# A change to a kernel

A Trainium2 kernel in raw Bass for eight cores. Each change is traced through the code before it is run; then its result is given, and at the end why.

## The inputs

From the reference program:

~~~python
D_MODEL = 1024
BATCH = 8
SEQ = 2048
DEPTH = 1
MEM_LEN = 256
ATT_HEADS = 8
ATT_KV_HEADS = 2
ATT_HEAD_DIM = 64
ATT_WIDTH = ATT_HEADS * ATT_HEAD_DIM
ATT_KV_WIDTH = ATT_KV_HEADS * ATT_HEAD_DIM
WINDOW = 128
ATT_BLOCK = 128
ROPE_THETA = 500000.0
ROPE_DIM = ATT_HEAD_DIM // 4
HG_HEADS = 4
HG_DIM = 128
HG_WIDTH = HG_HEADS * HG_DIM
HG_CHUNK = 64
MIX_WIDTH = ATT_WIDTH + HG_WIDTH
IN_COLS = ATT_WIDTH + 2 * ATT_KV_WIDTH + 4 * HG_WIDTH
X_HEADS = 4
X_HEAD_DIM = D_MODEL // X_HEADS
FFN_HIDDEN = -(-8 * D_MODEL // (3 * 256)) * 256
RMS_EPS = 1e-6
def setup_inputs(seed: int = 0) -> dict:
    key = jax.random.key(seed)
    ks = jax.random.split(key, 20)
    f32 = jnp.float32
    def w(k, shape, fan_in):
        return jax.random.normal(k, shape, f32) * (fan_in ** -0.5)
    def gain(k, shape):
        return 1.0 + 0.02 * jax.random.normal(k, shape, f32)
    x = jax.random.normal(ks[0], (BATCH, SEQ, D_MODEL), f32)
    mem = jax.random.normal(ks[1], (BATCH, MEM_LEN, D_MODEL), f32)
    offset = jax.random.randint(ks[2], (BATCH, 1), 0, 4096, dtype=jnp.int32)
    positions = offset + jnp.arange(SEQ, dtype=jnp.int32)[None, :]
    return {
        'x': x,
        'mem': mem,
        'positions': positions,
        'norm_mix': gain(ks[3], (DEPTH, D_MODEL)),
        'w_in': w(ks[4], (DEPTH, D_MODEL, IN_COLS), D_MODEL),
        'att_sinks': 0.5 * jax.random.normal(ks[5], (DEPTH, ATT_HEADS), f32),
        'att_out_gain': gain(ks[6], (DEPTH, ATT_WIDTH)),
        'hg_lb_logits': 0.5 * jax.random.normal(ks[7], (DEPTH + 1, HG_WIDTH), f32),
        'hg_out_gain': gain(ks[8], (DEPTH, HG_WIDTH)),
        'w_out': w(ks[9], (DEPTH, MIX_WIDTH, D_MODEL), MIX_WIDTH),
        'norm_xattn': gain(ks[10], (DEPTH, D_MODEL)),
        'norm_mem': gain(ks[11], (DEPTH, D_MODEL)),
        'w_xq': w(ks[12], (DEPTH, D_MODEL, D_MODEL), D_MODEL),
        'w_xkv': w(ks[13], (DEPTH, D_MODEL, 2 * D_MODEL), D_MODEL),
        'w_xo': w(ks[14], (DEPTH, D_MODEL, D_MODEL), D_MODEL),
        'norm_ffn': gain(ks[15], (DEPTH, D_MODEL)),
        'w_gate_up': w(ks[16], (DEPTH, D_MODEL, 2 * FFN_HIDDEN), D_MODEL),
        'w_down': w(ks[17], (DEPTH, FFN_HIDDEN, D_MODEL), FFN_HIDDEN),
        'norm_final': gain(ks[18], (D_MODEL,)),
    }
~~~

## The kernel

This version passes the check below. Parts that the changes do not touch are left out, as marked.

~~~python
import numpy as np
import concourse.bass as bass
import concourse.mybir as mybir
from concourse.bass_utils import run_bass_kernel_spmd
F32 = mybir.dt.float32
BF16 = mybir.dt.bfloat16
I32 = mybir.dt.int32
AF = mybir.ActivationFunctionType
ALU = mybir.AluOpType
S = 2048
DM = 1024
G = 512
# ... lines 13 to 51 left out
    def tick(self, key=None):
        self.n += 1
        if key is not None:
            self.log[key] = self.n
        return self.sem, self.step
    def at(self, key):
        return self.sem, self.log.get(key, 0) * self.step
# ... lines 59 to 62 left out
        self.before = None
# ... lines 64 to 67 left out
    def take(self, key, after=None):
        after, self.before = after or self.before, key
# ... lines 70 to 72 left out
    def back(self, key, tally):
        self.log["back", key] = (tally.name, tally.n)
# ... lines 75 to 88 left out
def _alloc(nc):
    M = Mem()
    M.xT = nc.dram_tensor("xT", [DM, S], F32, kind="ExternalInput").ap()
    M.memT = nc.dram_tensor("memT", [DM, MEM], F32, kind="ExternalInput").ap()
    M.pos = nc.dram_tensor("pos", [128, S], I32, kind="ExternalInput").ap()
    M.wu = nc.dram_tensor("wu", [NU, 128, 1024], F32, kind="ExternalInput").ap()
    M.prm = nc.dram_tensor("prm", [128, NPRM], F32, kind="ExternalInput").ap()
    M.cst = nc.dram_tensor("cst", [128, 6 * 128], F32, kind="ExternalInput").ap()
    M.yT = nc.dram_tensor("yT", [DM, S], F32, kind="ExternalOutput").ap()
    M.kvs = nc.dram_tensor("kvs", [128, 16 * MEM], BF16).ap()
    M.yv = M.yT.rearrange("(c p) t -> p c t", p=128)
    M.xv = M.xT.rearrange("(c p) t -> p c t", p=128)
    M.mv = M.memT.rearrange("(c p) t -> p c t", p=128)
    base = (nc.sbuf_base + 63) // 64 * 64
    def at(name, off, shape, dt):
        return nc.alloc_sbuf_tensor_at(name, shape, dt, offset=base + off)
# ... lines 105 to 115 left out
    M.X = [at("X%d" % g, O_X + 16384 * g, [128, 8, G], F32) for g in range(NGRP)]
    M.W = at("W", O_W, [128, NSLOT, 1024], BF16)
    M.H1 = [at("H1%d" % i, O_H1 + 8192 * i, [128, 8, G], BF16) for i in range(2)]
    M.ATT = [at("ATT%d" % i, O_MIX + 4096 * i, [128, 4, G], BF16) for i in range(2)]
    M.REC = [at("REC%d" % i, O_MIX + 8192 + 4096 * i, [128, 4, G], BF16) for i in range(2)]
    M.QA = at("QA", O_QKV, [128, 4, G], BF16)
    M.KA = at("KA", O_QKV + 4096, [128, 2, G], BF16)
    M.VA = at("VA", O_QKV + 6144, [128, 8, 128], BF16)
    new = run(O_X + 3 * 16384, O_W)
    M.COS = new("COS", [128, G], F32)
    M.SIN = new("SIN", [128, G], F32)
    M.T1 = new("T1", [128, G], F32)
    M.T2 = new("T2", [128, G], F32)
    M.PT = [new("PT%d" % i, [128, G], BF16) for i in range(4)]
    M.E = [new("E%d" % i, [128, G], BF16) for i in range(2)]
    M.QC = [new("QC%d" % i, [128, G], BF16) for i in range(2)]
    new = run(O_HG, nc.sbuf_usable_end - base)
    M.TH = [new("TH%d" % i, [128, G], F32) for i in range(2)]
    M.SQ = [new("SQ%d" % i, [128, G], F32) for i in range(2)]
    M.LG = [new("LG%d" % i, [128, G], F32) for i in range(2)]
    M.EN = [new("EN%d" % i, [128, G], F32) for i in range(2)]
    M.RO = [new("RO%d" % i, [128, G], F32) for i in range(2)]
    M.SG = [new("SG%d" % i, [128, G], F32) for i in range(2)]
    M.VR = [new("VR%d" % i, [128, G], BF16) for i in range(2)]
    M.QT = [new("QT%d" % i, [128, G], BF16) for i in range(2)]
    M.KT = [new("KT%d" % i, [128, G], BF16) for i in range(2)]
    M.KD = [new("KD%d" % i, [128, G], BF16) for i in range(2)]
    M.ST = [new("ST%d" % i, [128, 128], F32) for i in range(4)]
    M.SC = [new("SC%d" % i, [128, 128], F32) for i in range(4)]
    M.SGB = [new("SGB%d" % i, [128, 7, 128], BF16) for i in range(2)]
    M.SGC = [new("SGC%d" % i, [128, 128], BF16) for i in range(4)]
    M.AT = [new("AT%d" % i, [128, 2, G], F32) for i in range(2)]
    M.RA = new("RA", [128, 256], F32)
    assert 2 * O_HTF == 2 * O_HG + 32768
    new = run(O_TAIL, nc.sbuf_usable_end - base)
    M.DEN = new("DEN", [128, G], F32)
    M.NQ = [new("NQ%d" % i, [128, G], BF16) for i in range(2)]
    M.NR = new("NR", [128, G], F32)
    M.CB = new("CB", [128, 6, 128], BF16)
    M.PRM = new("PRM", [128, NPRM], F32)
    M.RST = new("RST", [128, G], BF16)
    M.LBT = new("LBT", [128, 20], F32)
    M.ES = new("ES", [128, 4], F32)
    M.EB = new("EB", [128, 4], F32)
    M.AQ = at("AQ", O_HG + 7 * 2048, [128, 2, G], BF16)
    M.MEMX = at("MEMX", O_X, [128, 8, MEM], F32)
    M.KV = at("KV", O_X, [128, 16, MEM], BF16)
    M.MN = at("MN", O_X + 8192, [128, 8, MEM], BF16)
    M.MQ = at("MQ", O_X + 12288, [128, 8, MEM], BF16)
    M.XVT = at("XVT", O_MIX, [128, 8, MEM], BF16)
    M.XW = at("XW", O_QKV, [128, 2, 1024], BF16)
    M.XE = [[at("XE%d%d" % (i, k), O_QKV + 4096 + 2048 * i + 1024 * k, [128, G], BF16) for k in range(2)] for i in range(2)]
    M.XO = [at("XO%d" % i, O_HG + 8192 * i, [128, 8, G], BF16) for i in range(2)]
    M.HTF = [at("HTF%d" % g, O_HTF + 8192 * g, [128, 8, G], BF16) for g in range(NGRP)]
    M.HID = at("HID", O_H1, [128, 8, S], BF16)
    M.GS = [at("GS%d" % i, O_QKV + 4096 + 2048 * i, [128, G], F32) for i in range(2)]
    M.NQ += [at("NQ%d" % (2 + i), O_TAIL - 2048 + 1024 * i, [128, G], BF16) for i in range(2)]
    M.NQ += [at("NQ%d" % (4 + i), O_QKV + 1024 * i, [128, G], BF16) for i in range(4)]
    M.FQ = [at("FQ%d" % c, O_HTF + 1024 * c, [128, G], BF16) for c in range(8)]
    M.PS = [nc.alloc_psum_tensor("PS%d" % i, [128, G], F32) for i in range(8)]
    M.PST = M.PS[4][:, :].bitcast(BF16)
    M.IDENT = M.CB[:, 0, :]
    M.ONES = M.CB[:, 1, :]
    M.PSW = M.CB[:, 2, :]
    M.MCUR = M.CB[:, 3, :]
    M.MPREV = M.CB[:, 4, :]
    M.MBLK = M.CB[:, 5, :]
# ... lines 183 to 206 left out
    q = [(x, g + 1) for x in QKV]
    return v + q[0:3] + [None] + q[3:7]
def works(hi, s):
    work = slots(hi)[s]
    return work if isinstance(work, list) else [work] if work else []
def ring_units(hi):
    lst = []
    for s in range(10):
        for work in works(hi, s):
            if work[0] == "kv":
                lst += [("kv", 2 * work[1] + k) for k in range(2)]
            elif work[0] == "xa":
                lst += [("xq", work[1] + k) for k in range(2 if work[1] % 2 == 0 else 0)]
            elif work[0] != "hv":
                lst.append(work)
    return lst
def _ring():
    lst = [(x, 0) for x in QKV[0:6]]
    for hi in range(NHALF):
        lst += ring_units(hi)
    return lst + [("wout", 2, m) for m in range(4, 8)] + [("xo", u) for u in range(6)] + [("wout", 3, m) for m in range(8)]
RINGPOS = {key: RING0 + i % 6 for i, key in enumerate(_ring())}
ASLOT = [0, 1, 2, 3, 6, 7, 8, 9]
BSLOT = [4, 5, 10, 11, 12, 13, 14, 15]
def slot_of(key):
    kind = key[0]
    if kind == "hg":
        return 8 * (key[2] // 2) + 2 * KIND[key[1]] + key[2] % 2
    if key in (("xo", 6), ("xo", 7)):
        return NSLOT + key[1] - 6
    if key == ("q3", 0):
        return slot_of(("hg", "g", 3))
    if key in RINGPOS:
        return RINGPOS[key]
    return (RING0 + key[1]) % NSLOT
def held(s):
    return ("hg", {v: k for k, v in KIND.items()}[s // 2 % 4], 2 * (s // 8) + s % 2)
def unit_of(key):
    kind = key[0]
    if kind == "hg":
        return U_HG + 4 * key[2] + {"f": 0, "q": 1, "g": 2, "v": 3}[key[1]]
    if kind in QKV:
        return {"k": U_KA, "v": U_VA, "qr": U_QR, "q0": U_QA, "q1": U_QA + 1, "q2": U_QA + 2, "q3": U_QA + 3}[kind]
    return {"wout": U_WO, "kv": U_KV, "xq": U_XQ, "xo": U_XO, "ffn": U_FFN}[kind] + key[-1]
class Plan:
    def __init__(self, nc, book):
        self.T = {}
# ... lines 254 to 260 stand in the diff
            self.T[name] = Tally(nc, name, book)
        for name in ["in_prm", "in_cst", "in_pos", "in_mem", "out_y", "in_kr", "in_qr0", "in_qr1", "in_qr2", "in_qr3", "out_kv", "in_xk", "in_xv"] + ["in_x0%d" % c for c in range(8)] + ["in_x%s%d" % (s, k) for s in ("1", "0r", "2", "3s", "2r", "3") for k in range(2)]:
            self.T[name] = Tally(nc, name, book, 16)
        for i in range(NSLOT + 2):
            self.T["w%d" % i] = Tally(nc, "w%d" % i, book, 16)
        def bufs(name, n):
            return [Buf("%s%d" % (name, i), book, self.T) for i in range(n)]
        self.ps = bufs("ps", 8)
        self.w = bufs("w", NSLOT + 2)
        self.h1 = bufs("h1", 2)
        self.nq = bufs("nq", 8)
        self.nr = bufs("nr", 1)[0]
        self.th, self.sq, self.lg, self.en = bufs("th", 2), bufs("sq", 2), bufs("lg", 2), bufs("en", 2)
        self.ro, self.sg, self.fq = bufs("ro", 2), bufs("sg", 2), bufs("fq", 8)
        self.vr, self.qt, self.kt, self.kd = bufs("vr", 2), bufs("qt", 2), bufs("kt", 2), bufs("kd", 2)
        self.pt, self.e, self.qc = bufs("pt", 4), bufs("e", 2), bufs("qc", 1)[0]
        self.at, self.ra, self.den = bufs("at", 2), bufs("ra", 1)[0], bufs("den", 1)[0]
        self.att, self.rec = bufs("att", 2), bufs("rec", 2)
        self.qa, self.ka, self.va = bufs("qa", 1)[0], bufs("ka", 2), bufs("va", 2)
        self.xe, self.xo, self.gs = bufs("xe", 4), bufs("xo", 2), bufs("gs", 2)
        self.bufs = (self.ps + self.w + self.h1 + self.nq + [self.nr] + self.th + self.sq + self.lg + self.en + self.ro + self.sg + self.fq
                     + self.vr + self.qt + self.kt + self.kd + self.pt + self.e + [self.qc] + self.at + [self.ra, self.den]
                     + self.att + self.rec + [self.qa] + self.ka + self.va + self.xe + self.xo + self.gs)
        self.bank = {}
        self.turn = 0
    def restart(self):
        for b in self.bufs:
            b.before = None
    def dense(self, key):
        self.bank[key] = self.turn
        self.turn = (self.turn + 1) % 3
        return self.bank[key]
def swa_combos(n):
    return [(kt, gg) for kt in ([1] if n == 0 else [0, 1]) for gg in range(2)]
def hg_bank(i):
    return 5 - i % 2
def hg_obank(i):
    return 5 + i % 2
def hg_sbank(i):
    return 3 + 2 * (i % 2)
def _ffn_order(t):
    n = len(THIRDS[t])
    if t == 0:
        return [(0, 0), (0, 1), (0, 2), (1, 0), (1, 1), (1, 2), (0, 3), (1, 3)] + [(jj, g) for jj in range(2, n) for g in range(NGRP)]
    return [(jj, g) for jj in range(n) for g in range(NGRP)]
FIN = [(0, 0, G), (1, 0, G), (2, 0, G), (3, 0, G // 2), (3, G // 2, G // 2)]
FFN_ORDER = [_ffn_order(t) for t in range(3)]
FFN_BASE = [0, 24, 46]
def pe_program(nc, M, P):
    pe, T, PS = nc.tensor, P.T, P.ps
# ... lines 311 to 331 left out
        if hi in SUMS:
# ... lines 333 to 375 left out
    def swap(x, g):
        src = M.KA[:, g % 2, :] if x == "k" else M.QC[0][:, :]
        pb = P.dense(("swap", x, g))
        pe.wait_ge(*T["act_copy"].at(("qc", x, g)))
# ... lines 380 to 459 left out
    def xo(g, m):
        key = ("xo", g, m)
        pb = P.dense(key)
        if g == 0 and m == 0:
            for h in range(4):
                pe.wait_ge(*T["act_copy"].at(("xb", h, 2)))
# ... lines 466 to 490 left out
                qkv(*work)
    def slot_swap(hi, s):
        for work in works(hi, s):
            if work[0] in ("k", "qr"):
                swap(*work)
    def hg_T(i):
        j = i % 2
        pe.wait_ge(*P.kt[j].full(("kt", i)))
        pe.wait_ge(*PS[4].take(("kdt", i)))
        for q in range(4):
            tr = pe.transpose(out=M.PST[:, q * 128:(q + 1) * 128], in_=M.KT[j][:, q * 128:(q + 1) * 128], identity=IDENT)
        tr.then_inc(*T["pe_hg"].tick())
        PS[4].fill(("kdt", i), T["pe_hg"])
    def hg_U(i):
        j = i % 2
        pe.wait_ge(*P.kd[j].full(("kdt", i)))
        pe.wait_ge(*P.vr[j].full(("v", i)))
        pe.wait_ge(*PS[6].take(("u", i)))
        pe.wait_ge(*PS[7].take(("u", i)))
        for c in range(8):
            q, hf = divmod(c, 2)
            pr = slice(hf * 64, (hf + 1) * 64)
            mm = pe.matmul(M.PS[6 + hf][:, q * 128:(q + 1) * 128], lhsT=M.KD[j][pr, q * 128:(q + 1) * 128],
                           rhs=M.VR[j][pr, q * 128:(q + 1) * 128], start=True, stop=True)
        mm.then_inc(*T["pe_hg"].tick(("u", i)))
        P.kd[j].back(("kdt", i), T["pe_hg"])
    def hg_A(i):
        j, xb = i % 2, hg_bank(i)
        pe.wait_ge(*P.qt[j].full(("qt", i)))
        pe.wait_ge(*PS[xb].take(("a", i)))
        for q in range(4):
            mm = pe.matmul(M.PS[xb][:, q * 128:(q + 1) * 128], lhsT=M.KT[j][:, q * 128:(q + 1) * 128],
                           rhs=M.QT[j][:, q * 128:(q + 1) * 128], start=True, stop=True)
        mm.then_inc(*T["pe_hg"].tick())
        PS[xb].fill(("a", i), T["pe_hg"])
        P.kt[j].back(("kt", i), T["pe_hg"])
    def hg_O(i):
        g, hd = divmod(i, 4)
        j, xb = i % 2, hg_obank(i)
        pe.wait_ge(*P.kt[j].full(("am", i)))
        pe.wait_ge(*PS[xb].take(("o", i)))
        for q in range(4):
            inter = [c for c in (2 * q, 2 * q + 1) if c > 0 or g > 0]
            mm = pe.matmul(M.PS[xb][:, q * 128:(q + 1) * 128], lhsT=M.VR[j][:, q * 128:(q + 1) * 128], rhs=M.KT[j][:, q * 128:(q + 1) * 128],
                           start=True, stop=False)
            for c in inter:
                if c == 0:
                    st = M.SGC[hd][:, :]
# ... lines 539 to 545 stand in the diff
        P.kt[j].back(("am", i), T["pe_hg"])
        P.qt[j].back(("qt", i), T["pe_hg"])
        P.vr[j].back(("v", i), T["pe_hg"])
    def hg_SS(i):
        j, sb = i % 2, hg_sbank(i)
        pe.wait_ge(*P.kd[j].full(("o2", i)))
        pe.wait_ge(*PS[sb].take(("ss", i)))
        pe.matmul(M.PS[sb][:, :], lhsT=ONES, rhs=M.KD[j][:, :], start=True, stop=True).then_inc(*T["pe_hg"].tick())
        PS[sb].fill(("ss", i), T["pe_hg"])
        P.kd[j].back(("o2", i), T["pe_hg"])
    def swa_sc(n, part):
        g, j = divmod(n, 4)
        q0 = j * 128
        for idx in range(2 * part, min(2 * part + 2, len(swa_combos(n)))):
            kt, gg = swa_combos(n)[idx]
            pr = slice(gg * 64, (gg + 1) * 64)
            kb = n - 1 + kt
            if j == 0 and idx == 0:
                pe.wait_ge(*T["in_kr"].at(g))
                for hh in range(4):
                    pe.wait_ge(*T["in_qr%d" % hh].at(g))
            pe.wait_ge(*PS[4 + idx % 2].take(("sc", n, idx)))
            pe.matmul(M.PS[4 + idx % 2][:, :].rearrange("p (a b) -> p a b", a=4), lhsT=M.KA[pr, kb // 4 % 2, (kb % 4) * 128:(kb % 4 + 1) * 128],
                      rhs=M.QA[pr, :, q0:q0 + 128], start=True, stop=True).then_inc(*T["pe_att"].tick())
            PS[4 + idx % 2].fill(("sc", n, idx), T["pe_att"])
        if part == 1 and j == 0 and g > 0:
            P.ka[(g - 1) % 2].back(g - 1, T["pe_att"])
        if part == 1 and j == 3:
            P.qa.back(g, T["pe_att"])
    def swa_av(n):
        g, j = divmod(n, 4)
        if j == 0:
            pe.wait_ge(*P.va[g % 2].full(g))
        pe.wait_ge(*PS[6].take(("so", n)))
        combos = swa_combos(n)
        last = len(combos) // 2 - 1
        for idx, (kt, gg) in enumerate(combos):
            kb = n - 1 + kt
            pe.wait_ge(*P.pt[idx].full(("pt", n, idx)))
            mm = pe.matmul(M.PS[6][gg * 64:(gg + 1) * 64, :], lhsT=M.VA[:, kb % 8, gg * 64:(gg + 1) * 64],
                           rhs=M.PT[idx][:, :], start=idx // 2 == 0, stop=idx // 2 == last)
        mm.then_inc(*T["pe_att"].tick())
        PS[6].fill(("so", n), T["pe_att"])
        if j == 0 and g > 0:
            P.va[(g - 1) % 2].back(g - 1, T["pe_att"])
        pe.wait_ge(*PS[7].take(("den", n)))
        for idx, (kt, gg) in enumerate(combos):
            mm = pe.matmul(M.PS[7][gg * 64:(gg + 1) * 64, :], lhsT=ONES[:, 0:64], rhs=M.PT[idx][:, :], start=idx // 2 == 0, stop=idx // 2 == last)
# ... lines 594 to 659 left out
    def x_scores(n):
        g, h = ITEMS[n]
        for b in range(4 if g == 0 else 0):
            pe.wait_ge(*T["act_copy" if b % 2 == 0 else "dve_copy"].at(("xa", h, b)))
# ... lines 664 to 703 left out
    for hi in range(NHALF):
# ... lines 705 to 804 left out
def act_program(nc, M, P):
    act, T, PS = nc.scalar, P.T, P.ps
    def root(key, pb, buf, dst, ncol, inv_n, after=None):
        act.wait_ge(*PS[pb].full(key))
        act.wait_ge(*buf.take(key, after))
        act.activation(out=dst[:, 0:ncol], in_=M.PS[pb][:, 0:ncol], func=AF.Ln, scale=inv_n, bias=EPS).then_inc(*T["act_r"].tick(("ln", key)))
        PS[pb].back(key, T["act_r"])
        act.wait_ge(*T["act_r"].at(("ln", key)))
        act.activation(out=dst[:, 0:ncol], in_=dst[:, 0:ncol], func=AF.Exp, scale=-0.5).then_inc(*T["act_r"].tick())
        buf.fill(key, T["act_r"])
    def square(tag, g, c, nq, src, ready, ncol=G, after=None):
# ... lines 816 to 818 left out
        act.activation(out=M.NQ[b][:, 0:ncol], in_=src, func=AF.Square).then_inc(*T["act_sq"].tick((tag, g, c)))
        P.nq[b].fill((tag, g, c), T["act_sq"])
# ... lines 821 to 825 left out
        if hi not in SUMS:
# ... lines 827 to 833 left out
    def copy_out(dst, key, pcols=G, src=None):
        pb = P.bank[key]
        act.wait_ge(*PS[pb].full(key))
        act.copy(out=dst, in_=M.PS[pb][:, 0:pcols]).then_inc(*T["act_copy"].tick(key))
        PS[pb].back(key, T["act_copy"])
    def qc_copy(x, g):
        pb = P.bank[x, g]
        if x in ("q0", "q1", "q2", "q3"):
            if x == "q0":
                act.wait_ge(*P.qa.take(g))
            copy_out(M.QA[:, int(x[1]), :], (x, g))
            return
        if x == "k":
            act.wait_ge(*P.ka[g % 2].take(g, g - 2))
            dst = M.KA[:, g % 2, :]
        else:
            dst = M.QC[0][:, :]
            for hh in range(4):
                act.wait_ge(*T["in_qr%d" % hh].at(g - 1))
        act.wait_ge(*PS[pb].full((x, g)))
        act.copy(out=dst, in_=M.PS[pb][:, :]).then_inc(*T["act_copy"].tick(("qc", x, g)))
    def va_copy(g):
        act.wait_ge(*P.va[g % 2].take(g, g - 2))
        copy_out(M.VA[:, 4 * (g % 2):4 * (g % 2) + 4, :].rearrange("p a b -> p (a b)"), ("v", g))
        P.va[g % 2].fill(g, T["act_copy"])
    def sin_tables(g):
        act.wait_ge(*T["dve_ang"].at(("cos", g)))
        act.activation(out=M.SIN[:, :], in_=M.SIN[:, :], func=AF.Sin, scale=M.PRM[:, 57:58]).then_inc(*T["act_sin"].tick())
        act.activation(out=M.COS[:, :], in_=M.COS[:, :], func=AF.Sin, scale=6.283185).then_inc(*T["act_sin"].tick(g))
    def hg_tanh(i):
        j, pb = i % 2, P.bank["hf", i]
        act.wait_ge(*PS[pb].full(("hf", i)))
        act.wait_ge(*P.th[j].take(i))
        act.activation(out=M.TH[j][:, :], in_=M.PS[pb][:, :], func=AF.Tanh, scale=0.5).then_inc(*T["act_gate"].tick(("tanh", i)))
        PS[pb].back(("hf", i), T["act_gate"])
    def hg_silu(kind, i):
        j, pb = i % 2, P.bank["h" + kind, i]
        buf, dst = (P.sq[j], M.SQ[j]) if kind == "q" else (P.sg[j], M.SG[j])
        act.wait_ge(*PS[pb].full(("h" + kind, i)))
        act.wait_ge(*buf.take(i))
        act.activation(out=dst[:, :], in_=M.PS[pb][:, :], func=AF.Silu).then_inc(*T["act_gate"].tick((kind, i)))
        PS[pb].back(("h" + kind, i), T["act_gate"])
        buf.fill(i, T["act_gate"])
    def hg_kdt(i):
        j = i % 2
        act.wait_ge(*PS[4].full(("kdt", i)))
        act.wait_ge(*P.kd[j].take(("kdt", i)))
        act.copy(out=M.KD[j][:, :], in_=M.PST[:, 0:512]).then_inc(*T["act_copy"].tick())
        PS[4].back(("kdt", i), T["act_copy"])
        P.kd[j].fill(("kdt", i), T["act_copy"])
    def hg_key(i):
# ... lines 885 to 890 stand in the diff
        act.wait_ge(*T["dve_state"].at((i - 2, "eb")))
        act.wait_ge(*T["act_gate"].at(("key", i)))
        act.activation(out=M.LG[j][:, :], in_=M.TH[j][:, :], func=AF.Ln, scale=-1.0, bias=1.0).then_inc(*T["act_gate"].tick(("ln", i)))
    def hg_exp(i):
        j = i % 2
        act.wait_ge(*T["dve_scan"].at(("b", i)))
        act.wait_ge(*P.en[j].take(i))
        act.activation(out=M.EN[j][:, :], in_=M.LG[j][:, :], func=AF.Exp, scale=-1.0).then_inc(*T["act_gate"].tick(("r", i)))
        act.activation(out=M.LG[j][:, :], in_=M.LG[j][:, :], func=AF.Exp).then_inc(*T["act_gate"].tick(("p", i)))
    def hg_v(i):
        j = i % 2
        act.wait_ge(*P.vr[j].take(("v", i)))
        copy_out(M.VR[j][:, :], ("hv", i))
        P.vr[j].fill(("v", i), T["act_copy"])
    def hg_o2(i):
        j, xb = i % 2, hg_obank(i)
        act.wait_ge(*PS[xb].full(("o", i)))
        act.wait_ge(*P.kd[j].take(("o2", i)))
        act.activation(out=M.KD[j][:, :], in_=M.PS[xb][:, :], func=AF.Square).then_inc(*T["act_sq"].tick(("o2", i)))
        P.kd[j].fill(("o2", i), T["act_sq"])
    def hg_root(i):
        root(("ss", i), hg_sbank(i), P.ro[i % 2], M.RO[i % 2], G, 1.0 / 128)
    def swa_exp(n, part):
        for idx in range(2 * part, min(2 * part + 2, len(swa_combos(n)))):
            act.wait_ge(*PS[4 + idx % 2].full(("sc", n, idx)))
            act.wait_ge(*P.e[idx % 2].take((n, idx)))
            act.activation(out=M.E[idx % 2][:, :], in_=M.PS[4 + idx % 2][:, :], func=AF.Exp, scale=0.125).then_inc(*T["act_exp"].tick())
            P.e[idx % 2].fill((n, idx), T["act_exp"])
            PS[4 + idx % 2].back(("sc", n, idx), T["act_exp"])
    def swa_den(n):
        act.wait_ge(*PS[7].full(("den", n)))
        act.wait_ge(*P.den.take(n))
        for hh in range(4):
            act.activation(out=M.DEN[:, hh * 128:(hh + 1) * 128], in_=M.PS[7][:, hh * 128:(hh + 1) * 128], func=AF.Ln,
                           bias=M.ES[:, hh:hh + 1]).then_inc(*T["act_r"].tick(("lnden", n)))
        PS[7].back(("den", n), T["act_r"])
        act.wait_ge(*T["act_r"].at(("lnden", n)))
        act.activation(out=M.DEN[:, :], in_=M.DEN[:, :], func=AF.Exp, scale=-1.0).then_inc(*T["act_r"].tick())
        P.den.fill(n, T["act_r"])
    def att_sq(hp):
        act.wait_ge(*P.at[hp % 2].full(hp))
        act.wait_ge(*P.en[1].take(("aq", hp)))
        act.activation(out=M.AQ[:, :, :], in_=M.AT[hp % 2][:, :, :], func=AF.Square).then_inc(*T["act_sq"].tick())
        P.en[1].fill(("aq", hp), T["act_sq"])
    def att_root(hp):
        root(("att", hp), 3, P.ra, M.RA, 256, 1.0 / 512)
    def norm_root(tag, g):
        root((tag, g), 3, P.nr, M.NR, MEM if tag == "mem" else G, 1.0 / DM)
# ... lines 939 to 946 left out
            elif work[0] == "xa":
                xa_copy(work[1])
            elif work[0] != "wout":
                qc_copy(*work)
    def kv_copy(p):
        if p % 2 == 0:
            copy_out(M.KV[:, 2 * p:2 * p + 2, :].rearrange("p a b -> p (a b)"), ("kv", p))
    def xa_copy(p):
        h, b = p // 2, 2 * (p % 2)
        s = ASLOT[2 * b]
        if h == 0:
            for k in range(2):
                act.wait_ge(*P.w[s + k].take("a", held(s + k)))
        pb = P.bank["xa", h, b]
        act.wait_ge(*PS[pb].full(("xa", h, b)))
        act.copy(out=M.W[:, s:s + 2, h * MEM:(h + 1) * MEM], in_=M.PS[pb][:, :].rearrange("p (a b) -> p a b", a=2)).then_inc(*T["act_copy"].tick(("xa", h, b)))
        PS[pb].back(("xa", h, b), T["act_copy"])
    def xb_copy(h):
        for b in (0, 2):
            s = BSLOT[2 * h + b // 2]
            act.wait_ge(*P.w[s].take("b", "xk" if h == 0 else held(s)))
            copy_out(M.W[:, s, 0:512], ("xb", h, b))
    def x_square(tag, g, c):
        first = {("n2", 1): ("n2", 0, 6 + c % 2) if c < 2 else ("n1", 0, c + 4) if c < 4 else None}
        square(tag, g, c, 8, M.X[g][:, c, :], T["dve_x"].at(("wout" if tag == "n2" else "xo", g, c)), after=first.get((tag, g)))
    def x_exp(n):
        for kt in range(2):
            pb = P.bank["xs", n, kt]
            act.wait_ge(*PS[pb].full(("xs", n, kt)))
            act.wait_ge(*P.xe[2 * (n % 2) + kt].take(n))
            act.activation(out=M.XE[n % 2][kt][:, :], in_=M.PS[pb][:, :], func=AF.Exp, scale=1.0 / 16).then_inc(*T["act_exp"].tick())
            PS[pb].back(("xs", n, kt), T["act_exp"])
            P.xe[2 * (n % 2) + kt].fill(n, T["act_exp"])
    def half(hi):
        a, b, c, d = 2 * hi, 2 * hi + 1, 2 * hi - 2, 2 * hi - 1
        n0, n1 = 2 * hi, 2 * hi + 1
        half_squares(hi, [0, 1])
        if hi > 0:
            hg_kdt(c)
        hg_tanh(a)
        hg_tanh(b)
        half_squares(hi, [2])
        hg_key(a)
        hg_silu("q", a)
        half_squares(hi, [3])
        if hi > 0:
            hg_kdt(d)
        hg_key(b)
# ... lines 995 to 1000 stand in the diff
            hg_silu("g", d)
# ... lines 1002 to 1011 stand in the diff
        slot(hi, 1)
        if hi > 0:
            hg_o2(d)
        if hi in SUMS and hi != 1:
            norm_root(*SUMS[hi])
        slot(hi, 2)
        swa_exp(n0, 0)
        slot(hi, 3)
        hg_exp(a)
        swa_exp(n0, 1)
        slot(hi, 4)
        hg_exp(b)
        swa_exp(n1, 0)
        slot(hi, 5)
        swa_den(n0)
        if hi > 0:
            att_root(hi - 1)
        swa_exp(n1, 1)
        slot(hi, 6)
        if hi > 0:
            hg_root(c)
        slot(hi, 7)
        if hi > 0:
            hg_root(d)
        if hi == 1:
            norm_root("mem", 0)
        swa_den(n1)
        slot(hi, 8)
        slot(hi, 9)
    act.wait_ge(*T["dve_set"].at("lb"))
    act.activation(out=M.LBT[:, 0:4], in_=M.LBT[:, 0:4], func=AF.Tanh, scale=0.5).then_inc(*T["act_set"].tick("lb"))
    act.activation(out=M.ES[:, :], in_=M.PRM[:, 58:62], func=AF.Exp).then_inc(*T["act_set"].tick("es"))
    act.activation(out=M.NR[:, 0:1], in_=M.PRM[:, 0:1], func=AF.Ln, scale=0.0, bias=1.0).then_inc(*T["act_set"].tick())
    for c in range(8):
        square("n1", 0, c, 4, M.X[0][:, c, :], x_ready(0, c))
    norm_root("n1", 0)
    sin_tables(0)
    for x in QKV:
        if x == "v":
            va_copy(0)
        else:
            qc_copy(x, 0)
    act.wait_ge(*T["dve_set"].at("lbt"))
    for hi in range(NHALF):
        half(hi)
# ... lines 1057 to 1066 stand in the diff
    att_root(7)
    xb_copy(2)
    hg_root(14)
    xb_copy(3)
    hg_root(15)
    for n in range(NIT):
        if n + 1 < NIT:
            x_exp(n + 1)
        for tag, g, c in XSQ.get(n, [])[0:2]:
            x_square(tag, g, c)
        act.wait_ge(*PS[3].full(("xd", n)))
        act.wait_ge(*P.den.take(("xd", n)))
        act.activation(out=M.DEN[:, :], in_=M.PS[3][:, :], func=AF.Ln).then_inc(*T["act_r"].tick(("lnx", n)))
        PS[3].back(("xd", n), T["act_r"])
        act.wait_ge(*T["act_r"].at(("lnx", n)))
        act.activation(out=M.DEN[:, :], in_=M.DEN[:, :], func=AF.Exp, scale=-1.0).then_inc(*T["act_r"].tick())
        P.den.fill(("xd", n), T["act_r"])
        for tag, g, c in XSQ.get(n, [])[2:]:
            x_square(tag, g, c)
        if n in XSUMS:
            norm_root(*XSUMS[n])
    for c in range(8):
        x_square("n3", 2, c)
    norm_root("n3", 2)
    for c in range(8):
        x_square("n3", 3, c)
    pair = 0
    for t, J in enumerate(THIRDS):
        for jj, g in FFN_ORDER[t]:
            pa = 4 + 2 * (pair % 2)
            act.wait_ge(*PS[pa].full((t, jj, g)))
            act.wait_ge(*P.gs[pair % 2].take((t, jj, g)))
            act.activation(out=M.GS[pair % 2][:, :], in_=M.PS[pa][:, :], func=AF.Silu).then_inc(*T["act_gate"].tick())
            PS[pa].back((t, jj, g), T["act_gate"])
            P.gs[pair % 2].fill((t, jj, g), T["act_gate"])
            pair += 1
            if t == 0 and (jj, g) == (0, 2):
                norm_root("n3", 3)
    def fin_squares(p, cs):
        g, t0, n = FIN[p]
        for c in cs:
            act.wait_ge(*T["dve_x"].at(("fin", p, c)))
            act.wait_ge(*P.fq[c].take((p, c)))
            act.activation(out=M.FQ[c][:, 0:n], in_=M.X[g][:, c, t0:t0 + n], func=AF.Square).then_inc(*T["act_sq"].tick())
            P.fq[c].fill((p, c), T["act_sq"])
    def fin_root(p):
        root(("fin", p), 3, P.nr, M.NR, FIN[p][2], 1.0 / DM)
    for p in range(len(FIN)):
# ... lines 1115 to 1119 left out
def dve_program(nc, M, P):
    dve, T, PS = nc.vector, P.T, P.ps
    GCOL = {"n1": 0, "n2": 8, "mem": 16, "n3": 24, "fin": 32}
    def scaled(tag, g, cs, src, dst, ncol=G):
        if cs[0] == 0:
            dve.wait_ge(*P.nr.full((tag, g)))
        for c in cs:
            col = GCOL[tag] + c
            dve.scalar_tensor_tensor(out=dst[:, c, 0:ncol], in0=src[:, c, 0:ncol], scalar=M.PRM[:, col:col + 1],
                                     in1=M.NR[:, 0:ncol], op0=ALU.mult, op1=ALU.mult).then_inc(*T["dve_h"].tick((tag, c, g)))
# ... lines 1130 to 1133 left out
        if hi not in SUMS:
# ... lines 1135 to 1159 left out
    def tables(g, step):
# ... lines 1161 to 1164 left out
        elif step == 1:
            dve.wait_ge(*t.at((g, 0)))
            dve.tensor_scalar(out=a, in0=a, scalar1=M.PRM[:, 56:57], scalar2=None, op0=ALU.mult).then_inc(*t.tick((g, 1)))
# ... lines 1168 to 1183 left out
        else:
            dve.wait_ge(*t.at((g, 7)))
            dve.tensor_tensor(out=M.COS[:, :], in0=a, in1=M.COS[:, :], op=ALU.subtract).then_inc(*t.tick(("cos", g)))
    def rope(x, g):
        t, pb, sb = T["dve_rope"], P.bank[x, g], P.bank["swap", x, g]
        dve.wait_ge(*T["act_sin"].at(g))
        if x == "qr":
            dve.wait_ge(*t.at(("k", g)))
        dve.wait_ge(*T["act_copy"].at(("qc", x, g)))
        dve.tensor_tensor(out=M.T1[:, :], in0=M.PS[pb][:, :], in1=M.COS[:, :], op=ALU.mult).then_inc(*t.tick())
        PS[pb].back((x, g), t)
        dve.wait_ge(*PS[sb].full(("swap", x, g)))
        dve.tensor_tensor(out=M.T2[:, :], in0=M.PS[sb][:, :], in1=M.SIN[:, :], op=ALU.mult).then_inc(*t.tick(("t2", x, g)))
        PS[sb].back(("swap", x, g), t)
        dve.wait_ge(*t.at(("t2", x, g)))
        if x == "k":
            dve.wait_ge(*T["in_kr"].at(g - 1))
        dve.tensor_tensor(out=M.QC[1 if x == "k" else 0][:, :], in0=M.T1[:, :], in1=M.T2[:, :], op=ALU.add).then_inc(*t.tick((x, g)))
    def add_x(key, g, m):
        pb = P.bank[key]
        dve.wait_ge(*PS[pb].full(key))
        dve.tensor_tensor(out=M.X[g][:, m, :], in0=M.PS[pb][:, :], in1=M.X[g][:, m, :], op=ALU.add).then_inc(*T["dve_x"].tick(key))
        PS[pb].back(key, T["dve_x"])
    def wout(g, m):
        if m == 0 and g != 1:
            for k in range(2):
                dve.wait_ge(*T["in_x%s%d" % ({0: "0r", 2: "2r", 3: "3"}[g], k)].at(0))
        pb = P.bank["wout", g, m]
        dve.wait_ge(*PS[pb].full(("wout", g, m)))
        dve.tensor_tensor(out=M.X[g][:, m, :], in0=M.PS[pb][:, :], in1=M.X[g][:, m, :], op=ALU.add).then_inc(*T["dve_x"].tick(("wout", g, m)))
        PS[pb].back(("wout", g, m), T["dve_x"])
    def hg_am(i):
        j, xb = i % 2, hg_bank(i)
        dve.wait_ge(*PS[xb].full(("a", i)))
        dve.tensor_tensor(out=M.KT[j][:, :].rearrange("p (a b) -> p a b", a=4), in0=M.PS[xb][:, :].rearrange("p (a b) -> p a b", a=4),
                          in1=M.MBLK.unsqueeze(1).broadcast_to([128, 4, 128]), op=ALU.mult).then_inc(*T["dve_mask"].tick())
        PS[xb].back(("a", i), T["dve_mask"])
        P.kt[j].fill(("am", i), T["dve_mask"])
    def hg_rec(i, c0, c1):
        t, j, hd = T["dve_state"], i % 2, i % 4
        for c in range(c0, c1):
            src = M.SC[hd] if c == 0 else M.ST[(c - 1) % 4]
            dst = M.SC[hd] if c == 7 else M.ST[c % 4]
            decay = M.EB[:, hd:hd + 1] if c == 0 else M.LG[j][:, c * 64 - 1:c * 64]
            if c == 0:
                dve.wait_ge(*T["pe_hg"].at(("u", i)))
            else:
                dve.wait_ge(*t.at((i, c - 1)))
# ... lines 1232 to 1240 stand in the diff
            PS[6].back(("u", i), t)
            PS[7].back(("u", i), t)
            dve.tensor_copy(out=M.EB[:, hd:hd + 1], in_=M.LG[j][:, 511:512]).then_inc(*t.tick((i, "eb")))
    def hg_og(i):
        j, xb, hd = i % 2, hg_obank(i), i % 4
        dve.wait_ge(*T["act_sq"].at(("o2", i)))
        dve.wait_ge(*P.sg[j].full(i))
        dve.scalar_tensor_tensor(out=M.SG[j][:, :], in0=M.PS[xb][:, :], scalar=M.PRM[:, 44 + hd:45 + hd], in1=M.SG[j][:, :],
                                 op0=ALU.mult, op1=ALU.mult).then_inc(*T["dve_mix"].tick(("og", i)))
        PS[xb].back(("o", i), T["dve_mix"])
    def hg_out(i):
        g, hd = divmod(i, 4)
        j, t = i % 2, T["dve_mix"]
        dve.wait_ge(*P.ro[j].full(("ss", i)))
        dve.wait_ge(*t.at(("og", i)))
        if hd == 0:
            dve.wait_ge(*P.rec[g % 2].take(g))
        dve.tensor_tensor(out=M.REC[g % 2][:, hd, :], in0=M.SG[j][:, :], in1=M.RO[j][:, :], op=ALU.mult).then_inc(*t.tick(("rec", i)))
        P.ro[j].back(("ss", i), t)
        P.sg[j].back(i, t)
    def hg_gate(i):
        j, t = i % 2, T["dve_gate"]
        dve.wait_ge(*T["act_gate"].at(("p", i)))
        dve.wait_ge(*P.kt[j].take(("kt", i), ("am", i - 2)))
        dve.tensor_tensor(out=M.KT[j][:, :], in0=M.TH[j][:, :], in1=M.EN[j][:, :], op=ALU.mult).then_inc(*t.tick())
        P.kt[j].fill(("kt", i), t)
        P.th[j].back(i, t)
        P.en[j].back(i, t)
        dve.wait_ge(*P.qt[j].take(("qt", i)))
        dve.tensor_tensor(out=M.QT[j][:, :], in0=M.SQ[j][:, :], in1=M.LG[j][:, :], op=ALU.mult).then_inc(*t.tick())
        P.qt[j].fill(("qt", i), t)
        P.sq[j].back(i, t)
    def hg_scan(i):
        j = i % 2
        dve.wait_ge(*T["act_gate"].at(("ln", i)))
        dve.tensor_tensor_scan(out=M.LG[j][:, :], data0=M.RST[:, :], data1=M.LG[j][:, :], initial=0.0, op0=ALU.mult,
                               op1=ALU.add).then_inc(*T["dve_scan"].tick(("b", i)))
    def swa_mask(n, part):
        for idx in range(2 * part, min(2 * part + 2, len(swa_combos(n)))):
            kt, gg = swa_combos(n)[idx]
            msk = M.MCUR if kt == 1 else M.MPREV
            dve.wait_ge(*P.e[idx % 2].full((n, idx)))
            dve.wait_ge(*P.pt[idx].take(("pt", n, idx)))
            dve.tensor_tensor(out=M.PT[idx][:, :].rearrange("p (a b) -> p a b", a=4), in0=M.E[idx % 2][:, :].rearrange("p (a b) -> p a b", a=4),
                              in1=msk.unsqueeze(1).broadcast_to([128, 4, 128]), op=ALU.mult).then_inc(*T["dve_mask"].tick())
            P.e[idx % 2].back((n, idx), T["dve_mask"])
            P.pt[idx].fill(("pt", n, idx), T["dve_mask"])
    def swa_att(n):
# ... lines 1289 to 1292 left out
        dve.tensor_tensor(out=M.AT[hp % 2][:, b, :], in0=M.PS[6][:, :], in1=M.DEN[:, :], op=ALU.mult).then_inc(*T["dve_mix"].tick(("at", n)))
# ... lines 1294 to 1296 left out
    def att_scale(hp, hh):
# ... lines 1298 to 1302 left out
        dve.scalar_tensor_tensor(out=M.ATT[g % 2][:, hh, 256 * k:256 * (k + 1)].rearrange("p (a b) -> p a b", a=2),
                                 in0=M.AT[hp % 2][:, :, hh * 128:(hh + 1) * 128], scalar=M.PRM[:, 40 + hh:41 + hh],
                                 in1=M.RA[:, :].rearrange("p (a b) -> p a b", a=2), op0=ALU.mult, op1=ALU.mult).then_inc(*T["dve_mix"].tick(("att", hh, g)))
# ... lines 1306 to 1385 left out
    dve.wait_ge(*T["act_set"].at("lb"))
    for k, (s1, s2) in enumerate([(0.25, -0.25), (-0.25, 0.25)]):
        dve.tensor_scalar(out=M.LBT[:, 4 * k + 4:4 * k + 8], in0=M.LBT[:, 0:4], scalar1=s1, scalar2=s2, op0=ALU.mult, op1=ALU.add).then_inc(*T["dve_set"].tick("lbt"))
# ... lines 1389 to 1399 left out
    for hi in range(NHALF):
# ... lines 1401 to 1427 left out
    def x_mul(n):
# ... lines 1429 to 1434 left out
        for kt in range(2):
            dve.wait_ge(*P.xe[2 * (n % 2) + kt].full(n))
            dve.tensor_tensor(out=M.XO[g % 2][:, 2 * h + kt, :], in0=M.XE[n % 2][kt][:, :], in1=M.DEN[:, :], op=ALU.mult).then_inc(*T["dve_mix"].tick(("xo", g, 2 * h + kt)))
# ... lines 1438 to 1460 left out
    for t, J in enumerate(THIRDS):
        for k, (jj, g) in enumerate(FFN_ORDER[t]):
            pa = 4 + 2 * (pair % 2)
            dve.wait_ge(*PS[pa + 1].full((t, jj, g)))
            dve.wait_ge(*P.gs[pair % 2].full((t, jj, g)))
            if k == 0:
                dve.wait_ge(*T["pe_proj"].at(("xs", NIT - 1, 1) if t == 0 else ("hid", t - 1, 7, 3)))
            dve.tensor_tensor(out=M.HID[:, jj, g * G:(g + 1) * G], in0=M.PS[pa + 1][:, :], in1=M.GS[pair % 2][:, :],
                              op=ALU.mult).then_inc(*T["dve_mix"].tick(("hid", t, jj, g)))
            PS[pa + 1].back((t, jj, g), T["dve_mix"])
            P.gs[pair % 2].back((t, jj, g), T["dve_mix"])
            pair += 1
            if t == 0 and 2 <= k <= 5:
                scaled("n3", 3, ALL[2 * (k - 2):2 * (k - 1)], M.X[3], M.HTF[3])
        if t < 2:
            for m in range(8):
                for g in range(NGRP):
                    add_x(("hid", t, m, g), g, m)
    def fin_add(p, m):
        g, t0, n = FIN[p]
        key = ("fin", p, m)
        pb = P.bank[key]
        dve.wait_ge(*PS[pb].full(key))
        x = M.X[g][:, m, t0:t0 + n]
        dve.tensor_tensor(out=x, in0=M.PS[pb][:, 0:n], in1=x, op=ALU.add).then_inc(*T["dve_x"].tick(key))
        PS[pb].back(key, T["dve_x"])
    def fin_scaled(p, cs):
        g, t0, n = FIN[p]
        if cs[0] == 0:
            dve.wait_ge(*P.nr.full(("fin", p)))
        for c in cs:
            x = M.X[g][:, c, t0:t0 + n]
            dve.scalar_tensor_tensor(out=x, in0=x, scalar=M.PRM[:, GCOL["fin"] + c:GCOL["fin"] + c + 1], in1=M.NR[:, 0:n],
                                     op0=ALU.mult, op1=ALU.mult).then_inc(*T["dve_h"].tick(("fin", c, p)))
        if cs[-1] == 7:
            P.nr.back(("fin", p), T["dve_h"])
    for p in range(len(FIN)):
        for m in range(8):
            fin_add(p, m)
            if p >= 1 and m >= 4:
                fin_scaled(p - 1, ALL[2 * m - 8:2 * m - 6])
    fin_scaled(len(FIN) - 1, ALL)
def pool_program(nc, M, P):
    pool, T = nc.gpsimd, P.T
    def load(key, after=None):
        s = slot_of(key)
        n = _unit_cols(unit_of(key))
        pool.wait_ge(*P.w[s].take(key, after))
# ... lines 1509 to 1523 stand in the diff
        pool.wait_ge(*T["pe_hg"].at(("o", i)))
        pool.tensor_scalar(out=M.SGC[hd][:, :], in0=M.SC[hd][:, :], scalar1=M.EB[:, hd:hd + 1], scalar2=1.0,
                           op0=ALU.mult, op1=ALU.mult).then_inc(*T["pool_state"].tick((i, 7)))
    def mem_squares():
        pool.wait_ge(*T["in_mem"].at(0))
        for k in range(4):
            pool.tensor_tensor(out=M.MQ[:, 2 * k:2 * k + 2, :], in0=M.MEMX[:, 2 * k:2 * k + 2, :], in1=M.MEMX[:, 2 * k:2 * k + 2, :],
                               op=ALU.mult).then_inc(*T["pool_sq"].tick("mem"))
    def half(hi):
        a, b, c, d = 2 * hi, 2 * hi + 1, 2 * hi - 2, 2 * hi - 1
# ... lines 1534 to 1542 stand in the diff
            hg_carry(c)
            hg_carry(d)
        if hi == 1:
            mem_squares()
        for key in lst[8:]:
            load(key)
    pool.dma_start(out=M.CB[:, :, :].rearrange("p a b -> p (a b)"), in_=M.cst[:, :]).then_inc(*T["in_cst"].tick(0))
    pool.wait_ge(*T["in_x05"].at(0))
    for x in QKV:
        load((x, 0))
    for kind, hd in (("f", 0), ("f", 1), ("q", 0), ("q", 1), ("v", 0), ("v", 1), ("f", 2), ("f", 3), ("q", 2), ("q", 3), ("g", 0), ("g", 1), ("v", 2), ("v", 3), ("g", 2), ("g", 3)):
        load(("hg", kind, hd))
    pool.wait_ge(*T["dve_set"].at("zero"))
    for hi in range(NHALF):
        half(hi)
    for m in range(4, 8):
        load(("wout", 2, m))
    for u in range(2):
        load(("xo", u))
# ... lines 1562 to 1571 stand in the diff
        load(("ffn", v))
    for v in range(6, len(FFN_UNITS)):
        s = slot_of(("ffn", v))
        load(("ffn", v), None if v >= NSLOT else "a" if s in ASLOT else "b")
def sp_program(nc, M, P):
    sp, T = nc.sync, P.T
    def x_load(name, g, src, k):
        sp.dma_start(out=M.X[g][:, 4 * k:4 * k + 4, :], in_=M.xv[:, 4 * k:4 * k + 4, src * G:(src + 1) * G]).then_inc(*T["in_x%s%d" % (name, k)].tick(0))
    def pos_load(g):
        sp.dma_start(out=M.T1[:, :].bitcast(I32), in_=M.pos[:, g * G:(g + 1) * G]).then_inc(*T["in_pos"].tick(g))
    def rope_rows(g):
        sp.wait_ge(*T["dve_rope"].at(("k", g)))
        sp.dma_start(out=M.KA[0:128:4, g % 2, :], in_=M.QC[1][0:128:4, :]).then_inc(*T["in_kr"].tick(g))
        sp.wait_ge(*T["dve_rope"].at(("qr", g)))
        for hh in range(4):
            sp.wait_ge(*T["act_copy"].at(("q%d" % hh, g)))
            sp.dma_start(out=M.QA[0:128:4, hh, :], in_=M.QC[0][hh:128:4, :]).then_inc(*T["in_qr%d" % hh].tick(g))
    sp.dma_start(out=M.PRM[:, :], in_=M.prm[:, :]).then_inc(*T["in_prm"].tick(0))
    for c in range(8):
        sp.dma_start(out=M.X[0][:, c, :], in_=M.xT[c * 128:(c + 1) * 128, 0:G]).then_inc(*T["in_x0%d" % c].tick(0))
    pos_load(0)
    rope_rows(0)
    pos_load(1)
    sp.wait_ge(*P.w[slot_of(("hg", "q", 1))].full(("hg", "q", 1)))
    for k in range(2):
        x_load("1", 1, 1, k)
    sp.wait_ge(*T["dve_h"].at(("n1", 7, 0)))
    sp.dma_start(out=M.MEMX[:, :, :], in_=M.mv[:, :, :]).then_inc(*T["in_mem"].tick(0))
    sp.wait_ge(*P.w[slot_of(("hg", "g", 3))].full(("hg", "g", 3)))
    for k in range(2):
        x_load("2", 2, 2, k)
    rope_rows(1)
    pos_load(2)
    sp.wait_ge(*T["dve_h"].at(("n1", 7, 2)))
    for k in range(2):
        x_load("3s", 2, 3, k)
    for p in (6, 7):
        sp.wait_ge(*T["act_copy" if p % 2 == 0 else "dve_copy"].at(("kv", p)))
    sp.dma_start(out=M.kvs[:, :], in_=M.KV[:, :, :].rearrange("p a b -> p (a b)")).then_inc(*T["out_kv"].tick(0))
    sp.wait_ge(*T["out_kv"].at(0))
    for k in range(2):
        x_load("0r", 0, 0, k)
    rope_rows(2)
    pos_load(3)
    sp.wait_ge(*T["dve_h"].at(("n1", 7, 3)))
    for k in range(2):
        x_load("2r", 2, 2, k)
    rope_rows(3)
# ... lines 1620 to 1635 left out
    M = _alloc(nc)
    P = Plan(nc, book)
# ... lines 1638 to 1761 left out
~~~

## The check

Each version is built for the chip and then run in the instruction-level simulator with its race detector on. The run must end, and the outputs must be finite and agree with the reference within bounds. A version can fail by a data race, a semaphore race, a deadlock, NaN or inf, wrong values, a read of memory that it has not written, or a refusal by the build. The simulator fills memory that was never written with NaN and refuses most reads of bytes that still belong to an earlier tile.

## Change 1, to the kernel above

~~~diff
--- before.py
+++ after.py
@@ -254,7 +254,7 @@
         for name in (
             "none",
             "pe_sum", "pe_proj", "pe_att", "pe_hg",
-            "act_sq", "act_r", "act_copy", "act_exp", "act_gate", "act_sin", "act_set",
+            "act_sq", "act_r", "act_copy", "act_exp", "act_gate", "act_sin", "act_set", "act_state",
             "dve_h", "dve_x", "dve_rope", "dve_ang", "dve_mask", "dve_mix", "dve_scan", "dve_state", "dve_copy", "dve_set",
             "dve_gate", "pool_state", "pool_sq",
         ):
@@ -539,7 +539,7 @@
                     pe.wait_ge(*T["pool_state"].at((i - 4, 7)))
                 else:
                     st = M.SGB[j][:, c - 1, :]
-                    pe.wait_ge(*T["pool_state"].at((i, c - 1)))
+                    pe.wait_ge(*T["act_state"].at((i, c - 1)))
                 mm = pe.matmul(M.PS[xb][:, c * 64:(c + 1) * 64], lhsT=st, rhs=M.QT[j][:, c * 64:(c + 1) * 64], start=False, stop=c == inter[-1])
         mm.then_inc(*T["pe_hg"].tick(("o", i)))
         PS[xb].fill(("o", i), T["pe_hg"])
@@ -885,6 +885,14 @@
         j, hd = i % 2, i % 4
         act.wait_ge(*T["act_gate"].at(("tanh", i)))
         act.activation(out=M.TH[j][:, :], in_=M.TH[j][:, :], func=AF.Identity, scale=M.LBT[:, 4 + hd:5 + hd], bias=M.LBT[:, 8 + hd:9 + hd]).then_inc(*T["act_gate"].tick(("key", i)))
+    def hg_states(i):
+        t, j = T["act_state"], i % 2
+        for c in range(7):
+            act.wait_ge(*T["dve_state"].at((i, c)))
+            if c == 0:
+                act.wait_ge(*T["pe_hg"].at(("o", i - 2)))
+            act.activation(out=M.SGB[j][:, c, :], in_=M.ST[c % 4][:, :], func=AF.Identity, scale=M.LG[j][:, c * 64 + 63:c * 64 + 64]).then_inc(*t.tick((i, c)))
+        P.lg[j].back(i, t)
     def hg_ln(i):
         j = i % 2
         act.wait_ge(*P.lg[j].take(i))
@@ -995,6 +1003,7 @@
         hg_silu("q", b)
         half_squares(hi, [4, 5])
         if hi > 0:
+            hg_states(c)
             hg_silu("g", c)
             half_squares(hi, [6, 7])
             att_sq(hi - 1)
@@ -1002,10 +1011,12 @@
         if hi == 1:
             norm_root(*SUMS[hi])
             hg_o2(c)
+            hg_states(d)
         if hi % 2 == 1 and hi < 7:
             sin_tables(hi // 2 + 1)
         if hi > 1:
             hg_o2(c)
+            hg_states(d)
         hg_ln(a)
         slot(hi, 0)
         hg_ln(b)
@@ -1057,10 +1068,12 @@
     hg_silu("g", 14)
     hg_kdt(14)
     hg_kdt(15)
+    hg_states(14)
     att_sq(7)
     hg_silu("g", 15)
     x_exp(0)
     hg_o2(14)
+    hg_states(15)
     xb_copy(0)
     hg_o2(15)
     xb_copy(1)
@@ -1232,9 +1245,9 @@
             if c == 7:
                 dve.wait_ge(*T["pool_state"].at((i - 4, 7)))
             elif c >= 4:
-                dve.wait_ge(*T["pool_state"].at((i, c - 4)))
+                dve.wait_ge(*T["act_state"].at((i, c - 4)))
             elif c == 0:
-                dve.wait_ge(*T["pool_state"].at((i - 1, 6)))
+                dve.wait_ge(*T["act_state"].at((i - 1, 6)))
             dve.scalar_tensor_tensor(out=dst[:, :], in0=src[:, :], scalar=decay,
                                      in1=M.PS[6 + c % 2][:, (c // 2) * 128:(c // 2 + 1) * 128], op0=ALU.mult, op1=ALU.add).then_inc(*t.tick((i, c)))
         if c1 == 8:
@@ -1509,15 +1522,6 @@
         dst = M.W[:, s, 0:n] if s < NSLOT else M.XW[:, s - NSLOT, 0:n]
         pool.dma_start(out=dst, in_=M.wu[unit_of(key), :, 0:n]).then_inc(*T["w%d" % s].tick())
         P.w[s].fill(key, T["w%d" % s])
-    def hg_states(i):
-        t, j = T["pool_state"], i % 2
-        for c in range(7):
-            pool.wait_ge(*T["dve_state"].at((i, c)))
-            if c == 0:
-                pool.wait_ge(*T["pe_hg"].at(("o", i - 2)))
-            pool.tensor_scalar(out=M.SGB[j][:, c, :], in0=M.ST[c % 4][:, :], scalar1=M.LG[j][:, c * 64 + 63:c * 64 + 64], scalar2=1.0,
-                               op0=ALU.mult, op1=ALU.mult).then_inc(*t.tick((i, c)))
-        P.lg[j].back(i, t)
     def hg_carry(i):
         hd = i % 4
         pool.wait_ge(*T["dve_state"].at((i, "eb")))
@@ -1534,9 +1538,6 @@
         lst = ring_units(hi)
         for key in lst[0:6]:
             load(key)
-        if hi > 0:
-            hg_states(c)
-            hg_states(d)
         for key in lst[6:8]:
             load(key)
         if hi > 0:
@@ -1562,10 +1563,8 @@
     pool.wait_ge(*P.qa.take("xw", 3))
     for u in (6, 7):
         load(("xo", u))
-    hg_states(14)
     for u in range(2, 6):
         load(("xo", u))
-    hg_states(15)
     for m in range(8):
         load(("wout", 3, m))
     for v in range(6):
~~~

### Trace

1. The diff, hunk by hunk.
- 254: a new Tally `act_state`, a compute semaphore.
- 539: `hg_O` waits `act_state` (i, c-1) for `SGB`.
- 885: `hg_states` on ScalarE, reading `ST[c % 4]` and a `LG[j]` column, writing `SGB[j][:, c, :]`.
- 995: `hg_states(c)` before `hg_silu("g", c)` when hi > 0.
- 1002: `hg_states(d)` after `hg_o2(c)`, for hi == 1 and hi > 1.
- 1057: tail calls for 14 and 15.
- 1232: `hg_rec` waits `act_state` for c in 4..6 and c == 0.
- 1509, 1534, 1562: the Pool version and its calls removed.

2. Semaphore and names. `self.T` gains `act_state` before any `Buf` uses it. One engine ticks it, seven per head, (0,0) = 1 to (15,6) = 112 at step 1. Is every head called? half(1) calls 0 and 1, half(7) calls 12 and 13, the tail 14 and 15. hi == 1 and hi > 1 are disjoint, so each d is called once, in the order 0, 1, ..., 15. Only ScalarE raises it, so each count has one meaning.

3. `pool_state` now holds only (i, 7) from `hg_carry`. `at` returns `self.log.get(key, 0)`, so an old key (i, c<7) still waited on would become a wait for 0. Printed users of such keys are the three changed sites; the remaining ones use (i-4, 7), which still ticks. Left-out lines cannot be inspected for others.

4. Operand legality. `act.activation(out=M.SGB[j][:, c, :], in_=M.ST[c % 4][:, :], func=AF.Identity, scale=M.LG[j][:, c * 64 + 63:c * 64 + 64])`: shapes [128,128] both, bf16 out to SBUF, F32 in, scale [128,1] F32. Columns run 63 to 447. The Trainium skill's ScalarE page gives func(scale * in + bias) with a per-partition pointer scale; a pointer scale without a bias appears in `sin_tables`. The result is ST times the decay, as the Pool op computed with its second multiply by 1.0. Values agree.

5. RAW on `ST`. Each c waits `dve_state` (i, c), ticked by the `hg_rec` instruction writing `ST[c % 4]`. For c = 0, 3, 6 the slots are 0, 3, 2. Closed.

6. WAR on `ST`. rec (i, 4) rewrites ST0 after `act_state` (i, 0); (i, 6) rewrites ST2 after (i, 2). The next head's c = 0 waits (i-1, 6), which also covers its c = 1..3, since the ticks come in order from one strict FIFO engine and the last implies the rest. c = 7 writes `SC`, guarded by `pool_state` (i-4, 7). Closed.

7. `SGB[j]`. WAR: c == 0 waits `pe_hg` ("o", i-2), the last matmul reading the same parity. For i = 0, 1 the key is absent and there is no earlier reader. RAW: `hg_O` waits (i, c-1) for c = 1..7, so 0..6. Closed.

8. `LG[j]` is now written and read on one engine. `hg_exp(i)` writes the exponential into `LG[j]` with tick ("p", i), and `hg_states(i)` reads a column as scale with no direct `act_gate` wait. Can the scale be stale? Chain: `hg_gate` waits ("p", i), fills kt; `hg_T` waits ("kt", i); `hg_kdt` waits bank 4 and fills kd; `hg_U` waits kd and ticks ("u", i); rec (i, 0) waits ("u", i) and ticks `dve_state` (i, 0), which `hg_states` waits on. The semaphore chain covers the write.

9. Overwrite of `LG[j]`. `hg_ln(i)` begins with `act.wait_ge(*P.lg[j].take(i))`. `P.lg[j].back(i, t)` now records `act_state` at (i, 6), so hg_ln(2) waits for the seventh tick. VectorE's readers are covered by the wait on ("eb") of i-2. In program order states(c) and states(d) precede `hg_ln(a)`. Closed.

10. Carry path. `hg_carry(i)` waits ("eb") and ("o", i), reads `SC` and `EB`, writes `SGC`. Does removal of states from Pool lose an order it relied on? `hg_O` waits (i-4, 7) for SGC, rec (i, 7) waits the same for `SC`, and `EB` is rewritten after that rec. None relied on Pool queue order.

11. Does VectorE lose order at rec c = 0 for `SC[hd]` and `EB`, written by head i-4? `act_state` (i-1, 6) follows `dve_state` (i-1, 6), which follows those writes. Closed.

12. Pool's weight loads can now issue earlier. Each starts with `pool.wait_ge(*P.w[s].take(key, after))`, so the slot's last reader holds it back. `mem_squares` keeps its `in_mem` wait.

13. Deadlock in a half. ScalarE now stalls in states(c) until rec(c, 6). Needed: U(c), so `hg_kdt(c)` and `hg_v(c)`, both earlier on ScalarE; ("o", c-2), previous heads. Rec's own waits on (c, 0..2) come from the same loop: trip 0 ticks after rec 0, rec 4 waits it. No cycle. states(d) needs U(d), whose banks 6 and 7 come back from rec(c, 7); that needs pool (c-4, 7), a previous carry. `hg_kdt(d)` precedes `hg_key(b)`. So the printed chain has no back edge.

14. Could rec(d) sit behind something ScalarE does only after states(d)? `hg_scan(a)` needs `hg_ln(a)`, which is after; `hg_ln(b)` waits ("eb", d). The VectorE order in the half (1306 to 1385) and the PE order (594 to 659) are left out. The printed slot tail `v + q[0:3] + [None] + q[3:7]` has eight entries after v for ten slots, which suggests two leading ones in that branch; their contents are left out. ScalarE's own `hg_o2(c)` was already before `hg_ln(a)`. No cycle is shown, and none can be excluded here.

15. Tail. states(14) follows `hg_kdt(14)` and `hg_kdt(15)`; states(15) follows `x_exp(0)` and `hg_o2(14)`. `hg_o2(14)` needs O(14), which needs states(14), already issued. `x_exp(0)` would cycle if PE placed x_scores(0) behind O(15). `x_exp(0)` already preceded `hg_o2(14)`, which fits scores ahead of O(14), but the PE tail is left out.

16. Tail aliasing. `HTF[2]` covers O_HG+32768 to +40960, so ST, SC and most of SGB. VectorE writes it after `P.nr.full(("n3", 2))`, a ScalarE root issued after states(15), in a strict FIFO; O(15), which reads SGB, precedes o2(15) on ScalarE too. `XO[1]` covers LG and EN; `x_mul` uses `M.DEN` from a later ScalarE exponential. Its exact wait lines are partly left out.

17. Weighing. Every moved access keeps a wait with the new tally, and arithmetic is unchanged. The riskiest new access is the same-engine read of `LG[j]` as scale, closed by `act.wait_ge(*T["dve_state"].at((i, c)))` through step 8's chain. The remaining risk is a queue-order cycle in left-out PE or VectorE lines. The forecast is a pass.

Verdict before the run: it passes the check (chance of passing: 80 in 100).

### Result

The version failed with a data race.

~~~text
RaceCondition: Single-core race (core 0)
WRITE(HTF2_131) without proper synchronization with prior op READ(SC0_93) which is Pool instruction #106, but this WRITE is only synchronized with Pool instructions through #97.
Prior Instruction I-11780 :  PL TensorScalarPtr out=[dt.bfloat16@SGC0_99_set:[[128, 128], [1, 128]]] in=[dt.float32@SC0_93_set:[[128, 128], [1, 128]], dt.float32@EB_115_set:[[4, 128], [1, 1]], 1] op0=AluOpType.mult reverse0=False op1=AluOpType.mult reverse1=False apply_transpose=False is_tensor_scalar_addr=False is_scalar_tensor_tensor=False is_tensor_tensor_scan=False negate_second_output=False  update:S[pool_state]++1
Current Instruction I-11029 : DVE TensorScalarPtr out=[dt.bfloat16@HTF2_131_set+1024:[[4096, 128], [1, 512]]] in=[dt.float32@X2_45_set+1024:[[4096, 128], [1, 512]], dt.float32@PRM_111_set+26:[[64, 128], [1, 1]], dt.float32@NR_109_set:[[512, 128], [1, 512]]] op0=AluOpType.mult reverse0=False op1=AluOpType.mult reverse1=False apply_transpose=False is_tensor_scalar_addr=False is_scalar_tensor_tensor=True is_tensor_tensor_scan=False negate_second_output=False  update:S[dve_h]++1
~~~

## Trying a fix

VectorE's current write is HTF2 from element 1024, with PRM column 26, so "n3" chunk 2. Its bytes cover SC0. The prior read is Pool's `hg_carry(12)`, #106. `hg_O` and `hg_rec` wait only for `(i - 4, 7)`, so the last carry awaited is 11; #97 fits it. Formerly `hg_states(14)` and `hg_states(15)` followed `hg_carry(12)` and `hg_carry(13)` in Pool's queue, and waits on their counts covered both carries. Removing Pool's `hg_states(14)` and `hg_states(15)` lost that. Chunk 7 likewise covers SGC0 and SGC1, written by the two carries. ScalarE must wait for `(13, 7)` before the "n3" root: one wait covers both carries and every later HTF write behind that root. After `hg_o2(14)` it sits where the old order already implied carry 13 complete.

~~~diff
--- before.py
+++ after.py
@@ -1075,4 +1075,5 @@
     hg_o2(14)
     hg_states(15)
+    act.wait_ge(*T["pool_state"].at((13, 7)))
     xb_copy(0)
     hg_o2(15)
~~~

The wait orders both last carries before ScalarE's root for ("n3", 2), and VectorE's `P.nr.full` carries that order to HTF2. Carry 13 needs "eb" and "o" of head 13, and the old version had it finished before `hg_o2(14)`, so no new cycle appears. No count changes. The remaining risk is another order lost with Pool's states in left-out tail lines, which this race hid; that weighs moderately. Chance of passing: 88 in 100.

The patched version passed the check.

The run confirms that the wait for `(13, 7)` closes the race and that no second fault or deadlock shows; the patched version was not run on a chip. It cures the fault. The change stays whole, but ScalarE's later tail work, starting with `xb_copy(0)`, can now be held by Pool's carries. By the printed order, a wait just before `norm_root("n3", 2)` would order the same writes; it was not tried. "#97 fits it" rests on left-out lines.

## Why change 1 failed

The deciding rule, from the message, is that the write needs a wait that reaches the carry's tick; a wait for carry 11 says nothing of a later instruction in Pool's queue. Before the change, `hg_O(15)` waited for the counts of Pool's `hg_states(15)`, and on one tally a later count includes both carries' ticks. On a chip the harm is unclear: a late `SGC0` write would hit `HTF[2]` c = 7, but much work lies between (not run).

The trace in hindsight. Step 10 went wrong: "None relied on Pool queue order." It took the (i-4, 7) waits to cover every carry and never ran the last trip, where half(7) still issues two carries that no later head awaits.

Step 16 came to the right overlap, naming `SC` under `HTF[2]`, but checked only ScalarE's and PE's order. It never asked which engine reads `SC` last; `in0=M.SC[hd][:, :]` in `hg_carry` answers that. Its byte range was right, but its list of covered tensors was short: `SGB` takes 2 × 1792 bytes and ends at O_HG + 40448, so `HTF[2]` covers all of it plus `SGC0` and `SGC1`.

Step 17's "Every moved access keeps a wait" looked only at moved accesses, not at the ones that stayed on Pool. Its "The remaining risk is a queue-order cycle" was therefore false: an unordered pair was left as well. Step 3's remark that (i-4, 7) "still ticks" is true but does not show that each tick is awaited.

To carry over. When a block leaves an engine and takes its semaphore ticks along, list the instructions that stay and check that each one's accesses, on the last trip too, are still ordered before their bytes are reused, under the same or another tensor's name. A wait for its tick, a wait for a later count or a chain through another engine will do.
